# A change to a kernel

A Trainium2 kernel in raw Bass. Each change is traced through the code before it is run; then its result is given, and at the end why.

## The inputs

From the reference program:

~~~python
D_MODEL = 1024
BATCH = 1
SEQ = 1024
DEPTH = 2
N_META = 16
D_MIX = 1024
FOURIER_HEADS = 4
FOURIER_HEAD_DIM = 64
D_FOURIER = FOURIER_HEADS * FOURIER_HEAD_DIM
POOL_WINDOWS = (2, 4, 8, 16)
N_POOL_GROUPS = 4
POOL_GROUP_DIM = 64
D_POOL = N_POOL_GROUPS * POOL_GROUP_DIM
MLA_HEADS = 4
QK_NOPE_DIM = 128
QK_ROPE_DIM = 64
V_HEAD_DIM = 128
D_ATTN = MLA_HEADS * V_HEAD_DIM
Q_LORA_RANK = 384
KV_LORA_RANK = 256
ROPE_THETA = 10000.0
QUERY_BLOCK = 128
NORM_EPS = 1e-6
IN_SIZES = (D_FOURIER, D_FOURIER, D_POOL, D_POOL, Q_LORA_RANK, KV_LORA_RANK, QK_ROPE_DIM, D_ATTN)
D_IN = 2 * D_FOURIER + 2 * D_POOL + Q_LORA_RANK + KV_LORA_RANK + QK_ROPE_DIM + D_ATTN
DEPTH_2 = 1
PLE_DIM = 256
N_BRANCHES = 4
BRANCH_WIDTH = D_MODEL // 4
HEAD_DIM = 64
N_HEADS = BRANCH_WIDTH // HEAD_DIM
S5_GROUP_CH = 16
S5_GROUPS = BRANCH_WIDTH // S5_GROUP_CH
S5_STATE = 64
RWKV_DECAY_LORA = 64
RWKV_AAA_LORA = 64
RWKV_GATE_LORA = 128
D_FF = 4 * D_MODEL
QBLOCK = 128
LN_EPS = 1e-5
def setup_inputs(seed=0):
    out = dict(first_inputs(seed))
    for name, value in second_inputs(seed + 1).items():
        if name != "x":
            out[name + "_2"] = value
    return out
def setup_inputs(seed=0):
    import zlib
    import numpy as np
    out = dict(_drawn_inputs(seed))
    spreads = {}
    factors = {'q_norm_w': 3.501, 'kv_norm_w': 2.747}
    for name, (base, spread) in spreads.items():
        noise = np.random.default_rng([zlib.crc32(name.encode()), seed]).standard_normal(out[name].shape)
        drawn = base * np.exp(spread * noise) if base else spread * noise
        out[name] = __import__('jax').numpy.asarray(drawn.astype(out[name].dtype))
    for name, factor in factors.items():
        out[name] = (out[name] * factor).astype(out[name].dtype)
    return out
~~~

## The kernel

This version passes the check below. Parts that the changes do not touch are left out, as marked.

~~~python
from contextlib import ExitStack, contextmanager
from functools import partial
import math
import numpy as np
import concourse.bass as bass
from concourse import mybir
F32 = mybir.dt.float32
I32 = mybir.dt.int32
FR = mybir.dt.float32r
ACT = mybir.ActivationFunctionType
ALU = mybir.AluOpType
AX = mybir.AxisListType.X
# ... lines 13 to 38 left out
class Core:
# ... lines 40 to 56 left out
    def place(self, name, shape, at, dt=F32):
        base = -(-self.nc.sbuf_base // 32) * 32
        with self.scope():
            if at > base:
                self.tensors += 1
                self.ctx.enter_context(self.nc.sbuf_tensor(f"fill_{self.tensors}", [P, (at - base) // 4], F32))
            assert -(-self.nc.sbuf_base // 32) * 32 == at
# ... lines 64 to 113 left out
        self.core, self.tiles, self.taken = core, tiles, 0
# ... lines 115 to 214 left out
        self.core, self.g, self.acc, self.hi, self.lo, self.nch, self.ch = core, g, acc, hi, lo, nch, ch
# ... lines 216 to 242 left out
class ScaledProducts:
    AHEAD = 4
    def __init__(self, core, n, hi, lo, src, scale, nch, ch, r, r_cols, rows, sq, follows):
        self.core, self.n, self.hi, self.lo, self.src, self.scale = core, n, hi, lo, src, scale
# ... lines 247 to 287 left out
    def scalar_start(self, act, ready):
        for k in range(KT):
            ready(act, k)
            self.core.nc.scalar.activation(self.hi(k), self.src(k), ACT.Copy, scale=self.scale(k)).then_inc(self.x_hi, 1)
            if k in self.squares:
                n = self.squares.index(k)
# ... lines 294 to 300 left out
        self.core.nc.vector.scalar_tensor_tensor(out=self.lo(k), in0=self.src(k), scalar=self.scale(k),
                                                 in1=self.hi(k).bitcast(F32), op0=ALU.mult, op1=ALU.subtract) \
# ... lines 303 to 483 left out
class PairedProducts:
# ... lines 485 to 492 left out
        self.core, self.io, self.hi, self.lo, self.w = core, io, hi, lo, core.weights
# ... lines 494 to 501 left out
        self.slots, self.before, last = [], [], {}
# ... lines 503 to 565 left out
    def scalar_weight(self, act, x):
        p, j = divmod(x, 7)
        if j in (self.S1, self.S3, self.S2, self.S4):
            act.wait_ge(self.w_sums, 4 * p + (self.S1, self.S3, self.S2, self.S4).index(j) + 1)
# ... lines 570 to 586 left out
    def tensor_pair(self, pe, p):
        nc = self.core.nc
        for j in range(7):
# ... lines 590 to 599 left out
            for kk in range(KT // 2):
# ... lines 601 to 603 left out
                if p == 0 and j in (self.S1, self.S3, self.S2, self.A22):
                    pe.wait_ge(self.t_lo_done, 4 * kk + (self.S1, self.S3, self.S2, self.A22).index(j) + 1)
# ... lines 606 to 652 left out
        self.core.nc.vector.scalar_tensor_tensor(out=self.quarter(p, i), in0=self.quarter(p, i), scalar=scale, in1=self.r[:, cols],
                                                 op0=ALU.mult, op1=ALU.mult).then_inc(self.step, 1)
    def vector_first(self, dve, p):
        before = self.STEPS * p
# ... lines 657 to 666 left out
        before = self.STEPS * p
# ... lines 668 to 853 left out
        self.core, self.io, self.hi, self.lo, self.r, self.stage = core, io, hi, lo, r, stage
# ... lines 855 to 1096 left out
        self.core, self.dve, self.slots, self.row_step, self.counts_in = core, dve, slots, row_step, counts_in
# ... lines 1098 to 1427 left out
(M_IDENT, M_HEADS, M_BEFORE, M_UPTO, M_LOW0, M_NEG_AFTER, M_NEG_FROM, M_KEY_BEFORE, M_LEVEL) = range(9)
# ... lines 1429 to 1477 left out
        self.core, self.io, self.gates, self.ybr, self.y_hi, self.y_lo = core, io, gates, ybr, y_hi, y_lo
# ... lines 1479 to 1492 left out
        core, nc, w, io = self.core, self.core.nc, self.core.weights, self.io
# ... lines 1494 to 1597 left out
def attention_branches(core, io, gates, masks, vecs, ybr):
# ... lines 1599 to 1617 left out
    count = HEADS2 * NQ2
# ... lines 1619 to 1641 left out
    with core.phase("at_f_in", "at_f_out", "at_fb0", "at_fb1", "at_qk0", "at_qk1", "at_v_in", "at_s5_in", "at_ones",
# ... lines 1643 to 1695 left out
        def _(pool):
            nc.gpsimd.memset(one[:], 1.0).then_inc(ones_set, 1)
            pool.wait_ge(ones_set, 1)
            for n, mask in enumerate((M_IDENT, M_NEG_FROM, M_NEG_AFTER)):
                nc.gpsimd.tensor_copy(exact[:, n, :], masks[:, mask, :]).then_inc(exact_set, 1)
# ... lines 1701 to 1873 left out
def rwkv_branch(core, io, gates, masks, vecs, ybr):
# ... lines 1875 to 1892 left out
    with core.phase("zeroed", "rw_diff", "rw_mix", "rw_act", "rw_prod", "rw_saved", "lora_in", "rw_kk", "rw_sq",
                    "rw_sums", "rw_sqrt", "rw_wide", "rw_spread", "rw_normed", "rw_decay", "rw_ones", "rw_step",
                    *[f"rw_in{m}" for m in range(8)]) as \
            (block, zeroed, diff, mixed, acted, prod, saved, lora_in, kk_ready, sq_ready, sums_done, sqrt_ready,
# ... lines 1897 to 1961 left out
        def _(act):
# ... lines 1963 to 1969 left out
            for n in range(6):
# ... lines 1971 to 1980 left out
                ins.then_inc(saved, 1)
                if kind == 0:
                    act.wait_ge(saved, n + 1)
# ... lines 1984 to 1992 left out
        def _(pe):
            def head_sums():
                pe.wait_ge(sq_ready, 1)
                for j in range(2):
                    for t in range(8):
                        at = 16 * j + 2 * t
                        last = nc.tensor.matmul(core.psum[:, 4, at:at + 2], sq[:, j, t * P:(t + 1) * P],
# ... lines 2000 to 2012 left out
            for n in range(6):
                kind, j = n // 2, n % 2
                rows = (slice(0, 64), slice(64, P), slice(0, P))[kind]
                if n >= 2:
                    pe.wait_ge(saved, n - 1)
# ... lines 2018 to 2135 left out
def rwkv_chunks(core, gates, masks, raw, xs, mids, state, ybr, rows_kept):
    nc = core.nc
    psum = core.psum
    count = T2 // P
# ... lines 2140 to 2143 left out
    more = core.sb("gram_more", [P, 2, 4, P])
    low = ybr[:, 0:4, :].rearrange("p a t -> p (a t)").rearrange("p (l h n) -> p l h n", l=2 + LEVELS - 1, h=4)
    low_halves = ybr[:, 0:4, :].rearrange("p a t -> p (a t)").rearrange("p (l x h n) -> p l x h n", l=8, x=2, h=4)
    halves_of = [slice(0, 64), slice(64, P)]
    crossed = [(slice(0, 64), slice(64, P)), (slice(64, P), slice(0, 64))]
    gram = ybr[:, 6:8, :].rearrange("p a t -> p (a t)").rearrange("p (i h n) -> p i h n", i=4, h=4)
    inv = xs[:, 6:8, :].rearrange("p a t -> p (a t)").rearrange("p (b m) -> p b m", b=2)
    def AT(c):
        return low[:, c % 2]
    def level(n):
        return low_halves[:, 1 + n, 0]
    def inverses(c):
        return inv[:, c % 2, 0:512].rearrange("p (i h n) -> p i h n", i=2, h=4)
    def whole(c):
        return inv[:, c % 2, 512:1024].rearrange("p (h n) -> p h n", h=4)
    def saved(c, i):
        return 6 * c + (1, 3, 4, 5, 6)[i]
    def kept(c, i):
        return more[:, i - 1] if c % 2 and i else gram[:, 3 * (c % 2) + i]
    def here(c):
        return slice(c * P, c * P + P)
    def there(c):
        return slice(c * P + 4, c * P + 4 + P)
    def r(c):
        return xs[:, 0:2, here(c)]
    def k(c):
        return xs[:, 2:4, here(c)]
    def v(c):
        return xs[:, 4:6, here(c)]
    def x(c):
        return raw[:, 0:2, there(c)]
    def b(c):
        return raw[:, 2:4, there(c)]
    def half(h, at=0):
        return slice(at + h * CH2, at + (h + 1) * CH2)
    def half_mask(i, rows):
        return masks[rows, i, rows].unsqueeze(1).broadcast_to([64, 4, 64])
    def half_ident():
        return ident[:].unsqueeze(1).broadcast_to([P, 4, 64])
    def grams_of(i):
        return psum[:, 6:8, 256 * (i % 2):256 * (i % 2) + 256].rearrange("p e (j n) -> p e j n", j=2)
    def by_halves(four_heads):
        return four_heads.rearrange("p (j e) n -> p e j n", e=2)
    def two_by_two(i):
        return masks[:, i, :].unsqueeze(1).unsqueeze(1).broadcast_to([P, 2, 2, P])
    def pair_banks(g):
        return psum[:, 2 * g:2 * g + 2, P:2 * P].rearrange("p x (h n) -> p x h n", h=2)
    with core.phase("c_zeroed", "c_diff", "c_exp", "c_scaled", "c_padded", "c_T", "c_Tsaved", "c_gram", "c_gsaved",
                    "c_level", "c_first", "c_y", "c_ysaved", "c_xy", "c_inv", "c_rhs", "c_rsaved", "c_u", "c_usaved",
                    "c_out", "c_osaved", "c_state", "c_stepped", "c_chain", "c_ident", "c_whole") as \
            (block, zeroed, diff_ready, exp_done, scaled_ready, padded_ready, T_done, T_saved, gram_done, gram_saved,
             level_ready, first_ready, y_done, y_saved, xy_done, inv_ready, rhs_done, rhs_saved, u_done, u_saved,
             out_done, out_saved, state_done, state_ready, dve_step, ident_ready, whole_ready):
        @block.scalar
        def _(act):
            def exponentials(h, i):
                rel, ld = raw[:, 6:8, half(h, 4)], raw[:, 4:6, half(h, 4)]
                if i == 0:
                    nc.scalar.activation(ybr[:, 4:6, half(h)], rel, ACT.Exp, scale=-1.0).then_inc(exp_done, 1)
                if i == 1:
                    act.wait_ge(diff_ready, h + 1)
                    nc.scalar.activation(ld, ld, ACT.Exp).then_inc(exp_done, 1)
                if i == 2:
                    act.wait_ge(exp_done, 3 * h + 1)
                    nc.scalar.activation(rel, rel, ACT.Exp).then_inc(exp_done, 1)
            act.wait_ge(rows_kept, 64)
            for i in range(3):
                exponentials(0, i)
            for c in range(-1, count + 1):
                for n in range(1, LEVELS):
                    if 0 <= c < count:
                        for g in range(2):
                            act.wait_ge(y_done, 24 * c + 4 * n + 2 * g - 2)
                            rows = slice(0, P) if n < LEVELS - 1 else halves_of[0]
                            nc.scalar.activation(XY[rows, 2 * g:2 * g + 2, :].rearrange("p h n -> p (h n)"),
                                                 psum[rows, 2 * g, 0:P], ACT.Copy).then_inc(y_saved, 1)
                    if c >= 1 and n == 1:
                        act.wait_ge(rhs_done, 2 * c)
                        nc.scalar.activation(rhs[:, 0, :], psum[:, 4, 0:256], ACT.Copy).then_inc(rhs_saved, 1)
                    if c >= 1 and n == 2:
# ... lines 2224 to 2230 stand in the diff
                        nc.scalar.activation(ybr[:, BR_RWKV:BR_RWKV + 2, here(c - 1)],
                                             psum[:, 4, 0:256].rearrange("p (j n) -> p j n", j=2), ACT.Copy) \
                            .then_inc(out_saved, 1)
                    if c == 0 and n <= 3:
# ... lines 2235 to 2240 stand in the diff
                        act.wait_ge(T_done, 2 * c + 4)
                        nc.scalar.activation(tm[:, (c + 1) % 2, 2].rearrange("p j n -> p (j n)"), psum[:, 7, 0:256],
                                             ACT.Copy).then_inc(T_saved, 1)
        @block.vector
        def _(dve):
            link = chain(dve, dve_step)
            def scale(h, i):
                now, old = half(h), half(h, 4)
                ins = None
                if i == 0:
                    dve.wait_ge(exp_done, 3 * h + 1)
                    ins = nc.vector.tensor_tensor(raw[:, 2:4, old], raw[:, 2:4, old], ybr[:, 4:6, now], ALU.mult)
                if i == 1:
                    ins = nc.vector.tensor_tensor(xs[:, 2:4, now], xs[:, 2:4, now], ybr[:, 4:6, now], ALU.mult)
                if i == 2:
                    dve.wait_ge(exp_done, 3 * h + 2)
                    ins = nc.vector.tensor_tensor(raw[:, 0:2, old], raw[:, 0:2, old], raw[:, 4:6, old], ALU.mult)
                if i == 3:
                    dve.wait_ge(exp_done, 3 * h + 3)
                    ins = nc.vector.tensor_tensor(xs[:, 0:2, now], xs[:, 0:2, now], raw[:, 6:8, old], ALU.mult)
                ins.then_inc(scaled_ready, 1)
            for h in range(2):
                nc.vector.tensor_tensor(raw[:, 4:6, half(h, 4)], raw[:, 6:8, half(h, 4)], raw[:, 4:6, half(h, 4)],
                                        ALU.subtract).then_inc(diff_ready, 1)
            gates.vector(dve)
            for i in range(4):
                scale(0, i)
            gates.vector(dve)
            for c in range(-1, count + 1):
                f = c + 1
                X, XT = inverses(f)[:, 0], inverses(f)[:, 1]
                for n in range(1, LEVELS):
                    if 0 <= c < count:
                        for g in range(2):
                            dve.wait_ge(xy_done, 24 * c + 4 * n + 2 * g - 2)
                            if n < LEVELS - 1:
                                both = inverses(c)[:, :, 2 * g:2 * g + 2, :]
                                nc.vector.tensor_tensor(both, both, pair_banks(g), ALU.subtract).then_inc(inv_ready, 1)
                            else:
                                nc.vector.tensor_scalar(whole(c)[0:64, 2 * g:2 * g + 2, 64:P], pair_banks(g)[0:64, 1],
                                                        -1.0, None, ALU.mult).then_inc(inv_ready, 1)
# ... lines 2282 to 2288 stand in the diff
                        if f == 0:
                            for rows in halves_of:
# ... lines 2291 to 2296 stand in the diff
                                                    .broadcast_to([64, 2, 2, 64]), ALU.mult).then_inc(gram_saved, 1)
                        dve.wait_ge(gram_saved, saved(f, 1))
                        for rows, other in crossed:
                            link(nc.vector.tensor_tensor(XT[other], AT(f)[rows, :, rows], half_mask(M_LEVEL, rows),
                                                         ALU.mult))
                    if 1 <= c < count and n == 3:
                        dve.wait_ge(state_done, 2 * c)
                        grown = rhs[:, 2, 0:P].rearrange("p (j n) -> p j n", j=2)
                        for rows in halves_of:
                            link(nc.vector.tensor_tensor(grown[rows], state[rows, :, rows],
                                                         psum[rows, 5, 0:P].rearrange("p (j n) -> p j n", j=2),
                                                         ALU.add))
                        for rows in halves_of:
                            nc.vector.tensor_tensor(state[rows, :, rows], grown[rows],
                                                    mids[rows, 2, :, c - 1:c].broadcast_to([64, 2, 64]), ALU.mult) \
                                .then_inc(state_ready, 1)
                    if f < count and n == 3:
                        if f == 0:
# ... lines 2315 to 2321 stand in the diff
                                .then_inc(gram_saved, 1)
        @block.gpsimd
        def _(pool):
            def widen(c):
                pool.wait_ge(inv_ready, 12 * c + 10)
                for rows, other in crossed:
                    nc.gpsimd.tensor_copy(whole(c)[rows, :, rows], inverses(c)[other, 1]).then_inc(whole_ready, 1)
            pool.wait_ge(gates.core.weights.split_done, gates.g0 + gates.split_next + 1)
            pool.wait_ge(rows_kept, 64)
            for f in range(count):
                pool.wait_ge(gram_saved, saved(f, 0))
                for n in range(1, LEVELS - 1):
                    if f:
                        pool.wait_ge(y_done, 24 * (f - 1) + 4 * n)
                    for rows in halves_of:
                        nc.gpsimd.tensor_tensor(level(n)[rows], AT(f)[rows, :, rows], half_mask(M_LEVEL + n, rows),
                                                ALU.mult).then_inc(level_ready, 1)
                if f:
                    widen(f - 1)
            widen(count - 1)
            pool.wait_ge(whole_ready, 2 * count)
        @block.tensor
        def _(pe):
            def grams(c, i):
                one, two = ((b(c), x(c)), (x(c), b(c)), (k(c), x(c)), (b(c), r(c)), (k(c), r(c)))[i]
                for j in range(2):
                    for e, rows in enumerate(halves_of):
                        last = nc.tensor.matmul(psum[:, 6 + e, 256 * (i % 2) + j * P:256 * (i % 2) + j * P + P],
                                                one[rows, j, :], two[rows, j, :], start=True, stop=True)
                        if j == 1:
                            last.then_inc(gram_done, 1)
            def start(c, step):
                if step == 0:
                    pe.wait_ge(scaled_ready, 4 if c < count // 2 else 8)
# ... lines 2356 to 2363 stand in the diff
                                                   masks[:, M_IDENT, :])
                    last.then_inc(T_done, 1)
# ... lines 2366 to 2376 stand in the diff
                time_major, GT, RBT, RKT = tm[:, c % 2], kept(c, 0), kept(c, 1), kept(c, 2)
                if step == 0:
                    pe.wait_ge(gram_saved, saved(c, 2))
                    pe.wait_ge(T_saved, 2 * c + 2)
                    if c:
                        pe.wait_ge(state_ready, 2 * c)
                        pe.wait_ge(out_saved, c)
                    for j in range(2):
                        for rows in halves_of:
                            nc.tensor.matmul(psum[rows, 4, j * P:(j + 1) * P], x(c)[:, j, rows], state[:, j, :],
                                             start=True, stop=False)
                        for e in range(2):
                            hd = 2 * j + e
                            for rows in halves_of:
                                last = nc.tensor.matmul(psum[rows, 4, hd * 64:(hd + 1) * 64], GT[:, hd, rows],
                                                        time_major[:, 2, j, e * 64:(e + 1) * 64],
                                                        start=False, stop=(e == 1))
                                if hd == 3:
                                    last.then_inc(rhs_done, 1)
                if step == 1:
                    pe.wait_ge(rhs_saved, c + 1)
                    pe.wait_ge(inv_ready, 12 * c + 12)
                    pe.wait_ge(whole_ready, 2 * c + 2)
                    pe.wait_ge(zeroed, min(c, 1) + 1)
                    for hd in range(4):
                        cols = slice(hd * 64, (hd + 1) * 64)
                        for rows in halves_of:
                            last = nc.tensor.matmul(psum[rows, 5, cols], whole(c)[:, hd, rows], rhs[:, 0, cols],
                                                    start=True, stop=True)
                            if hd == 3:
                                last.then_inc(u_done, 1)
                if step == 2:
                    pe.wait_ge(u_saved, c + 1)
                    pe.wait_ge(gram_saved, saved(c, 4))
                    for j in range(2):
                        for rows in halves_of:
                            nc.tensor.matmul(psum[rows, 4, j * P:(j + 1) * P], state[:, j, rows], r(c)[:, j, :],
                                             start=True, stop=False)
                        for e, rows in enumerate(halves_of):
                            hd = 2 * j + e
                            nc.tensor.matmul(psum[rows, 4, j * P:(j + 1) * P], rhs[:, 1, hd * 64:(hd + 1) * 64],
                                             RBT[:, hd, :], start=False, stop=False)
                        for e, rows in enumerate(halves_of):
                            last = nc.tensor.matmul(psum[rows, 4, j * P:(j + 1) * P], time_major[:, 2, j, rows],
# ... lines 2421 to 2426 stand in the diff
                                hd = 2 * j + e
                                nc.tensor.matmul(psum[rows, 5, j * 64:(j + 1) * 64], time_major[:, 0, j, rows],
                                                 rhs[:, 1, hd * 64:(hd + 1) * 64], start=True, stop=False)
                            for e, rows in enumerate(halves_of):
                                last = nc.tensor.matmul(psum[rows, 5, j * 64:(j + 1) * 64], time_major[:, 1, j, rows],
                                                        time_major[:, 2, j, rows], start=False, stop=True)
                                if j == 1:
                                    last.then_inc(state_done, 1)
            for n in range(2):
                gates.wait_read(pe, gates.piece // KT - 2 + n)
            for c in range(-1, count + 1):
                X, XT = inverses(c)[:, 0], inverses(c)[:, 1]
                f = c + 1
                for n in range(1, LEVELS):
                    if 0 <= c < count:
                        if n < LEVELS - 1:
                            pe.wait_ge(level_ready, 10 * c + 2 * n)
                        for g in range(2):
                            if n == 1:
                                pe.wait_ge(first_ready, 2 * c + 2)
                            else:
                                pe.wait_ge(inv_ready, 12 * c + 2 * n + g - 3)
                            for hd in (2 * g, 2 * g + 1):
                                to = slice(64 * (hd % 2), 64 * (hd % 2) + 64)
                                if n == LEVELS - 1:
                                    last = nc.tensor.matmul(psum[0:64, 2 * g, to], AT(c)[0:64, hd, 64:P], X[0:64, hd, :],
                                                            start=True, stop=True)
                                    continue
                                for rows, other in crossed:
                                    last = nc.tensor.matmul(psum[other, 2 * g, to], level(n)[rows, hd, :], X[rows, hd, :],
                                                            start=True, stop=True)
                                    if hd % 2:
# ... lines 2459 to 2466 stand in the diff
                            if n == 1 and c:
                                pe.wait_ge(inv_ready, 12 * c + g - 1)
                            to = pair_banks(g)
                            for e in range(2):
                                hd = 2 * g + e
                                if n == LEVELS - 1:
                                    last = nc.tensor.matmul(to[0:64, 1, e, :], XY[0:64, hd, :], XT[0:64, hd, :],
                                                            start=True, stop=True)
                                    continue
                                for rows, other in crossed:
                                    nc.tensor.matmul(to[other, 0, e, :], XT[rows, hd, :], XY[rows, hd, :],
                                                     start=True, stop=True)
                                    last = nc.tensor.matmul(to[rows, 1, e, :], XY[rows, hd, :], XT[rows, hd, :],
                                                            start=True, stop=True)
                                    if e:
# ... lines 2482 to 2489 stand in the diff
        self.core, self.ident = core, ident
        self.at = self.FIN_AT
        self.yg = self.home("s5_rows", [P, S5_G, P])
        self.fin = h_all[:, 5:7, 0:T2].rearrange("p a (t n) -> p a t n", t=8)
        assert self.at == self.SMALL_AT
        self.pw = self.home("s5_powers", [P, 2, SC + 1, 8])
        self.aw = self.home("s5_shift_powers", [P, 3, 7, 8])
        self.bb = self.home("s5_bbar", [P, 3, 8, S5_CH])
        self.at = self.SHORT_AT
        self.par = self.home("s5_par", [P, 3, 8])
        self.bc = self.home("s5_bc", [P, 4, 8, S5_CH])
        self.tmp = self.home("s5_tmp", [P, 16, 8])
        self.rnd = self.home("s5_round", [P, 8], I32)
        self.products = self.home("s5_products", [P, 2, 4 * 8])
        self.at = self.LATE_AT
        self.u = self.home("s5_u", [P, 2, T2])
        self.ug = self.home("s5_ug", [P, S5_G, NCH])
        self.kt = self.home("s5_scan_tmp", [P, 2, 2, T2])
        self.hout = self.home("s5_out", [P, 2, S5_G, (SC + 1) * S5_CH])
        self.glu = self.home("s5_glu", [P, 2, 2, P])
        self.scratch = h_all[:, 3, 0:T2].rearrange("p (a n) -> p a n", a=2)
    def home(self, name, shape, dt=F32):
        at = self.at
        self.at += -(-4 * math.prod(shape[1:]) // 64) * 64
        return self.core.place(name, shape, at, dt)
    SEMAPHORES = ("s5_dve", "s5_exp", "s5_ang", "s5_sin", "s5_par_in", "s5_bc_in", "s5_u_in",
                  "s5_out_made", "s5_out_cleared")
    def begin(self, semaphores):
        (self.stepped, self.exp_ready, self.ang_ready, self.sin_ready, self.par_in, self.bc_in,
         self.u_in, self.out_made, self.out_cleared) = semaphores
    def sync_parameters(self, sp, io):
        sp.dma_start(self.par[:], io["s5_par"]).then_inc(self.par_in, 16)
        sp.dma_start(self.bc[:], io["s5_bc"]).then_inc(self.bc_in, 16)
    def load_rows(self, act, io):
        for m in range(2):
            act.dma_start(self.u[:, m, :], io["proj2"][P_S5 + m]).then_inc(self.u_in, 16)
            for i in range(SC):
                act.dma_start(self.ug[S5_CH * i:S5_CH * (i + 1), 8 * m:8 * m + 8, :],
                             io["proj2"][P_S5 + m].rearrange("(g c) (i n) -> i c g n", g=8, i=SC)[i]) \
                    .then_inc(self.u_in, 16)
    def wait_rows(self, eng):
        eng.wait_ge(self.u_in, 16 * 2 * (SC + 1))
    def scalar_clear(self, act):
        for e in range(2):
            rows = slice(64 * e, 64 * e + 64)
            for part in range(2):
                out = self.hout[rows, part].rearrange("p (t e) n -> p t e n", e=2)[:, :, 1 - e, :]
                self.core.nc.scalar.activation(out, self.ident[rows, 0:1].unsqueeze(2).broadcast_to(out.shape), ACT.Copy,
                                               scale=0.0).then_inc(self.out_cleared, 1)
    def scalar_step(self, act):
        act.wait_ge(self.par_in, 16)
        self.core.nc.scalar.activation(self.tmp[:, 0, :], self.par[:, 2, :], ACT.Exp).then_inc(self.exp_ready, 1)
    def scalar_angle(self, act):
        nc, tmp = self.core.nc, self.tmp
        act.wait_ge(self.ang_ready, 1)
        nc.scalar.activation(tmp[:, 1, :], tmp[:, 1, :], ACT.Exp).then_inc(self.exp_ready, 1)
        nc.scalar.activation(tmp[:, 4, :], tmp[:, 2, :], ACT.Sin).then_inc(self.sin_ready, 1)
        nc.scalar.activation(tmp[:, 5, :], tmp[:, 2, :], ACT.Sin, scale=0.5).then_inc(self.sin_ready, 1)
    def vector(self, dve):
        nc = self.core.nc
        self.link = link = chain(dve, self.stepped)
        def tt(o, a, b_, op):
            link(nc.vector.tensor_tensor(o, a, b_, op))
        def ts(o, a, s1, s2, op0, op1=ALU.bypass):
            link(nc.vector.tensor_scalar(o, a, s1, s2, op0, op1) if s2 is not None
                 else nc.vector.tensor_scalar(o, a, s1, None, op0))
        self.tt, self.ts = tt, ts
    def cmul(self, out_re, out_im, ar, ai, br, bi, p, q):
        tt = self.tt
        tt(p, ar, br, ALU.mult)
        tt(q, ai, bi, ALU.mult)
        tt(p, p, q, ALU.subtract)
        tt(q, ar, bi, ALU.mult)
        tt(out_im, ai, br, ALU.mult)
        tt(out_im, out_im, q, ALU.add)
        return p
    def vector_angle(self, dve):
        nc, tt, ts, link, rnd = self.core.nc, self.tt, self.ts, self.link, self.rnd
        lre, lim = self.par[:, 0, :], self.par[:, 1, :]
        dt, mag, ang, turns, t1 = (self.tmp[:, i, :] for i in (0, 1, 2, 3, 10))
# ... lines 2570 to 2881 left out
def output_and_mlp(core, io, gates, ybr, r, vecs, ones, ident):
# ... lines 2883 to 2900 left out
    kept = [[core.place("w_kept", [P, KT, P], at + n * row, FR) for at in kept_at] for n in range(2)]
# ... lines 2902 to 3139 left out
        self.core, self.half, self.tiles, self.sm, self.bank = core, half, tiles, small, bank
# ... lines 3141 to 3240 left out
        self.core.nc.scalar.activation(self.x(k), self.x(k), ACT.Identity, bias=self.b(k), scale=self.g(k)) \
# ... lines 3242 to 3247 left out
class BlockMlp:
# ... lines 3249 to 3257 left out
    def __init__(self, core, io, x, x_hi, x_lo, hidden, total, r, values, firsts, norms, semaphores):
        self.core, self.io, self.x, self.x_hi, self.x_lo, self.hidden = core, io, x, x_hi, x_lo, hidden
# ... lines 3260 to 3285 left out
        self.act_ops, self.dve_ops, self.banks, self.before, latest = [0], [0], [], [], {4: None, 0: None, 2: None}
        for e, (half, kind, q, d, end) in enumerate(self.doubles):
# ... lines 3288 to 3303 left out
        self.last = self.chunks.index((1, 1, 0, 0, 0))
        self.last_double = self.doubles.index((1, 1, 0, 0, self.last + 3))
    def where(self, j):
        return self.chunks[j]
    def double(self, j):
        return next(e for end, e in sorted(self.ended.items()) if end >= j)
    def operand(self, j):
        half, second, q, pair, group = self.where(j)
        place = self.ORDERS[second].index(q)
# ... lines 3313 to 3378 left out
        return self.slot(self.core.weights.sums, j) if self.where(j)[2] in self.SUMS else self.raw[j % 3][:, 0:4]
# ... lines 3380 to 3500 left out
    def total_part(self, e, below, c):
        half, kind, q, d, end = self.doubles[e]
# ... lines 3503 to 3510 left out
        self.core.nc.scalar.activation(self.first_part(e, below, c), self.bank_pair(e), ACT.Copy, scale=scale) \
# ... lines 3512 to 3529 left out
    def value(self, pe, m):
        e = self.doubles.index((0, 2, None, m, None))
# ... lines 3532 to 3537 left out
    def make(self, block):
        nc, core, w = self.core.nc, self.core, self.core.weights
        before, after = self.firsts
# ... lines 3541 to 3605 left out
        def _(pe):
            for j in range(self.n):
# ... lines 3608 to 3612 left out
                if j == self.chunks.index((0, 1, 0, 0, 0)):
# ... lines 3614 to 3637 left out
        def _(act):
# ... lines 3639 to 3642 left out
            def squared(e, below, c):
                half, kind, q, d, end = self.doubles[e]
# ... lines 3645 to 3655 left out
            for j in range(self.n):
                e = self.ended.get(j - 2)
                half, kind, q, d, end = self.doubles[e or 0]
# ... lines 3659 to 3666 left out
                half, kind, q, d, end = self.doubles[e or 0]
# ... lines 3668 to 3750 left out
        def _(dve):
# ... lines 3752 to 3775 left out
            def gate_values(m):
                part = self.total[:, m, :]
                e = self.doubles.index((0, 2, None, m, None))
# ... lines 3779 to 3781 left out
            def gated_sum(m):
                part = self.total[:, m, :]
                e = self.doubles.index((0, 2, None, m, None))
# ... lines 3785 to 3795 left out
            for j in range(self.n):
# ... lines 3797 to 3799 left out
                half, kind, q, d, end = self.doubles[e or 0]
# ... lines 3801 to 3827 left out
                half, kind, q, d, end = self.doubles[e or 0]
# ... lines 3829 to 3837 left out
                if j == self.chunks.index((0, 1, 0, 0, 0)):
# ... lines 3839 to 3928 left out
def second_tables():
# ... lines 3930 to 3934 left out
    m[:, M_BEFORE] = r < c
    m[:, M_UPTO] = r <= c
# ... lines 3937 to 3977 left out
        core = Core(nc, ctx)
# ... lines 3979 to 3988 left out
        core.weights = Weights(core, tiles)
# ... lines 3990 to 4015 left out
~~~

## The check

Each version is built for the chip and then run in the instruction-level simulator with its race detector on. The run must end, and the outputs must be finite and agree with the reference within bounds. A version can fail by a data race, a semaphore race, a deadlock, NaN or inf, wrong values, a read of memory that it has not written, or a refusal by the build. The simulator fills memory that was never written with NaN and refuses most reads of bytes that still belong to an earlier tile.

## Change 1, to the kernel above

~~~diff
--- before.py
+++ after.py
@@ -2224,7 +2224,7 @@
                         act.wait_ge(u_done, 2 * c)
                         nc.scalar.activation(rhs[:, 1, :], psum[:, 5, 0:256], ACT.Copy, scale=-1.0) \
                             .then_inc(u_saved, 1)
-                    if c >= 1 and n == 3:
+                    if c >= 1 and n == 4:
                         act.wait_ge(out_done, 2 * c)
                         if c == 1:
                             act.wait_ge(scaled_ready, 8)
@@ -2235,6 +2235,8 @@
                         exponentials(1, n - 1)
                     if c + 1 < count and n == 3:
                         act.wait_ge(T_done, 2 * c + 3)
+                        if c >= 1:
+                            act.wait_ge(state_done, 2 * c)
                         nc.scalar.activation(tm[:, (c + 1) % 2, 0:2].rearrange("p a j n -> p (a j n)"), psum[:, 6, :],
                                              ACT.Copy).then_inc(T_saved, 1)
                     if c + 1 < count and n == 4:
@@ -2282,7 +2284,7 @@
                     if c == 0 and n <= 4:
                         scale(1, n - 1)
                     if f < count and n == 1:
-                        dve.wait_ge(gram_done, 10 * f + 4)
+                        dve.wait_ge(gram_done, 10 * f + 2)
                         nc.vector.tensor_tensor(by_halves(AT(f)), grams_of(0), two_by_two(M_BEFORE), ALU.mult) \
                             .then_inc(gram_saved, 1)
                     if f < count and n == 2:
@@ -2291,6 +2293,7 @@
                                 nc.vector.tensor_copy(ident[rows], masks[rows, M_IDENT, rows]).then_inc(ident_ready, 1)
                         if f < 2:
                             nc.vector.memset(whole(f)[64:P, :, 0:64], 0.0).then_inc(zeroed, 1)
+                        dve.wait_ge(gram_done, 10 * f + 4)
                         for rows in halves_of:
                             nc.vector.tensor_tensor(by_halves(X)[rows], grams_of(1)[rows, :, :, rows],
                                                     masks[rows, M_LOW0, rows].unsqueeze(1).unsqueeze(1)
@@ -2315,7 +2318,7 @@
                             dve.wait_ge(ident_ready, 2)
                         nc.vector.tensor_tensor(X, half_ident(), X, ALU.subtract).then_inc(first_ready, 1)
                         nc.vector.tensor_tensor(XT, half_ident(), XT, ALU.subtract).then_inc(first_ready, 1)
-                    for i, at, mask in ((2, 4, M_BEFORE), (3, 5, M_UPTO), (4, 6, M_UPTO)):
+                    for i, at, mask in ((2, 5, M_BEFORE), (3, 5, M_UPTO), (4, 6, M_UPTO)):
                         if f < count and n == at:
                             dve.wait_ge(gram_done, 10 * f + (8, 8, 10)[i - 2])
                             nc.vector.tensor_tensor(by_halves(kept(f, i - 2)), grams_of(i), two_by_two(mask), ALU.mult) \
@@ -2356,8 +2359,10 @@
                     if c:
                         pe.wait_ge(gram_saved, saved(c - 1, 4))
                     grams(c, 0)
+                if step == 1:
+                    pe.wait_ge(gram_saved, saved(c, 0))
                     grams(c, 1)
-                if step == 1:
+                if step == 2:
                     pe.wait_ge(gram_saved, saved(c, 1))
                     for n in range(4):
                         last = nc.tensor.transpose(psum[:, 6, n * P:(n + 1) * P], (b(c), k(c))[n // 2][:, n % 2, :],
@@ -2366,11 +2371,12 @@
                     for j in range(2):
                         last = nc.tensor.transpose(psum[:, 7, j * P:(j + 1) * P], v(c)[:, j, :], masks[:, M_IDENT, :])
                     last.then_inc(T_done, 1)
-                if step == 2:
+                if step == 3:
                     pe.wait_ge(T_saved, 2 * c + 2)
                     grams(c, 2)
+                if step == 4:
                     grams(c, 3)
-                if step == 3:
+                if step == 5:
                     pe.wait_ge(gram_saved, saved(c, 3))
                     grams(c, 4)
             def end(c, step):
@@ -2421,6 +2427,7 @@
                                                     RKT[:, 2 * j + e, :], start=False, stop=True)
                             if j == 1:
                                 last.then_inc(out_done, 1)
+                if step == 3:
                     if c + 1 < count:
                         for j in range(2):
                             for e, rows in enumerate(halves_of):
@@ -2459,8 +2466,10 @@
                                         last.then_inc(y_done, 1)
                             if n == LEVELS - 1:
                                 last.then_inc(y_done, 2)
-                    if c >= 1 and n <= 3:
-                        end(c - 1, n - 1)
+                    if c >= 1 and n <= 4:
+                        end(c - 1, (0, 1, 3, 2)[n - 1])
+                    if f < count and n == 5:
+                        start(f, 3)
                     if 0 <= c < count:
                         for g in range(2):
                             pe.wait_ge(y_saved, 12 * c + 2 * n + g - 1)
@@ -2482,8 +2491,8 @@
                                         last.then_inc(xy_done, 1)
                             if n == LEVELS - 1:
                                 last.then_inc(xy_done, 2)
-                    if f < count and n in (1, 3, 4, 6):
-                        start(f, (1, 3, 4, 6).index(n))
+                    if f < count and n != 4:
+                        start(f, (0, 1, 2, 3, 4, 5)[n - 1])
 class S5Inputs:
     FIN_AT, SMALL_AT, LATE_AT, SHORT_AT = 44032, 52224, 57344, 192512
     def __init__(self, core, ident, h_all):
~~~

### Trace

1. The hunks, in order.
- ACT: the copy of bank 4 to `ybr`, with its `out_done` wait, moves from n == 3 to n == 4.
- ACT: the copy of bank 6 into `tm[:, (c + 1) % 2, 0:2]` at n == 3 gains a wait `state_done >= 2 * c` for c >= 1.
- DVE: the `AT(f)` product waits for `gram_done` 10f+2 in place of 10f+4.
- DVE: the wait for 10f+4 now stands at n == 2, ahead of the reads of `grams_of(1)`.
- DVE: the product of gram 2 moves from n == 4 to n == 5.
- PE: `grams(c, 1)` becomes start step 1, after `gram_saved >= saved(c, 0)`; the transposes become step 2.
- PE: `grams(c, 2)` is step 3, `grams(c, 3)` step 4, `grams(c, 4)` step 5.
- PE: the state matmuls into bank 5 leave end step 2 for a new end step 3.
- PE: end steps run in the order `(0, 1, 3, 2)[n - 1]` for n = 1 to 4, and `start(f, 3)` stands before the second half of n == 5.
- PE: the other start steps run at n = 1, 2, 3, 5, 6.

2. The number of levels. `level_ready` reaches 10 per chunk with two increments for each n in `range(1, LEVELS - 1)`. So LEVELS is 7 and n runs 1 to 6. The index tuple `(0, 1, 2, 3, 4, 5)[n - 1]` is in bounds at n = 6, and `(0, 1, 3, 2)[n - 1]` at n = 4.

3. Grams 0 and 1 (banks 6 and 7). Each `grams` adds 2 to `gram_done`. For f = 0, PE issues gram 0 at n = 1, DVE waits for 2, reads, and raises `gram_saved` to 1 = saved(0, 0). PE at n = 2 waits for 1, so gram 1 does not write these banks during the read. DVE at n = 2 waits for 4, and its two products give `gram_saved` 3 = saved(0, 1). PE step 2 at n = 3 waits for 3 before the transposes. For f = 4 the values are 42, 25, 44, 27 in the same order. Closed by `pe.wait_ge(gram_saved, saved(c, 0))`.

4. Grams 2 to 4. Can PE write gram 3 while DVE reads gram 2 in the same banks? The tuple `(8, 8, 10)[i - 2]` makes DVE wait for 10f+8, which is after gram 3. Both are issued at n = 5 of PE, and DVE handles both at n = 5, after its xy waits for n = 5, which PE meets before gram 3. Gram 4 waits for saved(f, 3) = 6f+5. Step 3 has `pe.wait_ge(T_saved, 2 * c + 2)`, and ACT makes those copies at n = 3 and 4. No cycle appears here.

5. Is `kept(f, ...)` overwritten too early? It shares slots with `kept(c - 1, ...)`. RBT and RKT are now read at PE n = 4 in end step 2. DVE writes RBT's slot at n = 5 after gram 3's `gram_done`, and RKT's at n = 6 after gram 4's. PE issues gram 3 later than the out matmuls, and the Trainium skill's TensorE page has matmuls complete in program order. The overwrite is ordered.

6. `tm`. At trip c, ACT overwrites slot (c + 1) % 2, which end(c - 1, 3) reads. The new `act.wait_ge(state_done, 2 * c)` covers parts 0 and 1. Part 2 is overwritten at ACT n = 4, after `act.wait_ge(out_done, 2 * c)` on the same queue, and the out matmuls are behind the state ones on PE. Trip c = 1: `state_done` 2 comes from end(0, 3), whose j == 1 loop adds one for each of two e. Good.

7. Deadlock over the moved ACT waits? ACT at n = 3 of trip 1 does its y copies first, then waits for `state_done`. PE reaches end(0, 3) after the first half of n = 3, which needs `inv_ready` from n = 2 and `level_ready`. None of these needs ACT's n = 3 wait. `out_done` at n = 4 is produced before PE's second half of n = 4. At c = 8 (T2 // P, if 8) step 3 does nothing and step 2 still runs, so the last output is made. No cycle.

8. End step 3 at PE, trip c = 1, n = 3. What orders its read of `rhs[:, 1, hd * 64:(hd + 1) * 64]`? The writer is ACT at n == 2: `act.wait_ge(u_done, 2 * c)`, then the activation into `rhs[:, 1, :]` from `psum[:, 5, 0:256]`, with `u_saved`. Previously the state matmuls stood inside `if step == 2:`, behind `pe.wait_ge(u_saved, c + 1)`. The new block `if step == 3:` has no wait, and step 2 now comes at n = 4, later.

9. Could another wait imply it? PE waits between end(0, 1) at n = 2 and end(0, 3) at n = 3 are listed for c = 1.
- Second half of n = 2: `y_saved` 12+4+g-1 = 15, 16. ACT raises these by its y copies for n = 2, which stand ahead of the `rhs[:, 1]` copy on its queue.
- start(2, 1): `gram_saved` saved(2, 0) = 13, raised by DVE.
- First half of n = 3: `level_ready` 16 from the Pool, and `inv_ready` 12+6+g-3 = 15, 16, from DVE's n = 2 work, which depends on PE's `xy_done`.
None depends on the ACT copy finishing. The `y_saved` that would follow it on ACT (17, 18) is waited for only after end(0, 3).

10. So PE reads `rhs[:, 1]` with nothing ordering it after ACT's write. The same matmuls write `psum[rows, 5, j * 64:(j + 1) * 64]`, while ACT may still read `psum[:, 5, 0:256]`. That is one bank and the same columns; the PSUM page of the Trainium skill names a TensorE write beside a ScalarE read in one bank and quadrant a collision.

11. `state` itself. DVE at n == 3 waits for `state_done >= 2 * c` and then writes `state[rows, :, rows]`. Out matmuls at PE n = 4 read `state[:, j, rows]` and need the old state of chunk c - 1. Formerly `state_done` came after them on PE; now it comes before. PE's n = 4 first half waits for `inv_ready` 12c+5 and 12c+6, which DVE raises ahead of the state update. DVE has no wait for `out_done`. Read and write are unordered in trips 1 to count - 1, and a read after the update would also give wrong values.

12. Weighing. The gram and `tm` moves are closed by their waits. Two orderings are lost by moving the state matmuls: the `u_saved` wait (with bank 5), met first at trip 1, n = 3, and the out read of `state` against DVE's update shortly after. Both are missing on every schedule, so the race detector should report one. Stale or wrong values would only be a later consequence. The forecast is a data race.

Verdict before the run: it fails with a data race (chance of passing: 3 in 100).

### Result

The version failed with a data race.

~~~text
RaceCondition: Single-core race (core 0)
READ(rhs_134) without proper synchronization with prior op WRITE(rhs_134) which is Activation instruction #553, but this READ is only synchronized with Activation instructions through #552.
Prior Instruction I-15173 : ACT Activation wait:S[c_u_16]>=2 out=[dt.float32@rhs_134_set+256:[[768, 128], [1, 256]]] in=[dt.float32@psum_set+2560:[[4096, 128], [1, 256]], 0, -1, 0] func=ActivationFunctionType.Copy  update:S[c_usaved_16]++1
Current Instruction I-16307 :  PE Matmult out=[dt.float32@psum_set+2560:[[4096, 64], [1, 64]]] in=[dt.float32@rhs_134_set+256:[[768, 128], [1, 64]], dt.float32@time_major_133_set:[[1536, 128], [1, 64]]] start_tensor_calc=True stop_tensor_calc=False tile_size=(128, 64) tile_position=(0, 0) 
~~~

## Trying a fix

Steps 8 to 10 found it: I-16307 is end step 3's PE Matmult reading `rhs[:, 1]` after ACT's I-15173 (#553), with PE synchronized only through #552; `u_saved` must order it. Step 11's unordered `state` update is the same loss and needs `out_done` on DVE.

~~~diff
--- before.py
+++ after.py
@@ -2310,4 +2310,5 @@
                                                          psum[rows, 5, 0:P].rearrange("p (j n) -> p j n", j=2),
                                                          ALU.add))
+                        dve.wait_ge(out_done, 2 * c)
                         for rows in halves_of:
                             nc.vector.tensor_tensor(state[rows, :, rows], grown[rows],
@@ -2430,4 +2431,5 @@
                 if step == 3:
                     if c + 1 < count:
+                        pe.wait_ge(u_saved, c + 1)
                         for j in range(2):
                             for e, rows in enumerate(halves_of):
~~~

`u_saved` c + 1 orders both the `rhs` read and the bank 5 write after ACT's copy at n == 2. `out_done` 2 * c keeps the old `state` until the output matmuls finish. The new risk is a cycle: DVE at n == 3 waits for PE at n == 4, which needs `inv_ready` 12c+5 and 12c+6, already raised by DVE, and ACT's earlier copies. No cycle appears; a further hidden ordering fault remains possible. Chance of passing: 88 in 100.

The patched version passed the check.

The patched version passed, so both waits build, end without deadlock and satisfy the race detector; it was not run on a chip. The patch cures the fault and keeps the state matmuls ahead of the out matmuls. DVE at n == 3 now holds the `state` update, and the `first_ready` work behind it, for matmuls that PE issues at n = 4. Neither wait was tested alone, so the run does not prove the need for `out_done`.

## Why change 1 failed

A consumer on another engine needs a wait covering its producer. The Trainium skill's overview page calls engines independent and unsynchronised access a real hazard. Before the change, the head of end step 2 held `u_saved` for both groups, and `state_done` came after the out matmuls. A chip could read a stale `rhs` (not run).

The trace in hindsight. The forecast was right. Step 8 decided it by finding the lost `u_saved` wait, and step 9 ruled out every other wait between the two end steps. Its counts of 15 and 16, 13, and `level_ready` 16 recount correctly, and the message confirms the pair.

Step 7 writes "if 8" for the trip count `T2 // P`, since the lines that set T2 and P are left out; nothing rests on it. The message does not name step 10's bank 5 overlap or step 11's `state` hazard, and neither was run alone. In the patched version `u_saved` covers bank 5, and `out_done` covers the out matmuls' reads of `state`, which `state_done` no longer does.

To carry over. When a block is split out of a step that opens with semaphore waits and is then run before that step, list the waits it inherited, and check what its completion semaphore used to imply about the work ahead of it.
